# PEER stage: four fewer parked expert tiles, gates of the first four keys kept on chip, and earlier loads before the weighted sums

A Trainium2 kernel in raw Bass, reviewed for correctness before it was run.

## The reference

~~~python
import jax
import jax.numpy as jnp
from jax import lax
import numpy as np
D_MODEL = 1024
BATCH = 1
SEQ = 512
DEPTH = 1
CHUNK = 64
N_META = 16
Q_BLOCK = 128
A_HEADS = 8
A_HEAD_DIM = 64
A_KV_RANK = 128
IDX_HEADS = 8
IDX_DIM = 64
TOPK_MAX = 256
B_HEADS = 8
B_HEAD_DIM = 64
DECAY_LORA = 64
AAA_LORA = 64
GATE_LORA = 128
B_LNX_EPS = 64e-5
PEER_HEADS = 8
PEER_NKEYS = 128
PEER_QDIM = 256
PEER_HALF = PEER_QDIM // 2
PEER_TOPK = 16
PEER_EXPERTS = PEER_NKEYS * PEER_NKEYS
A_WIDTH = A_HEADS * A_HEAD_DIM
B_WIDTH = B_HEADS * B_HEAD_DIM
N_BRANCH = 2
A_SIZES = (A_WIDTH, A_KV_RANK, IDX_HEADS * IDX_DIM, IDX_DIM, IDX_HEADS)
B_SIZES = (B_WIDTH, B_WIDTH, B_WIDTH, DECAY_LORA, AAA_LORA, GATE_LORA)
B_COLS = sum(B_SIZES)
GATE_COLS = N_BRANCH * D_MODEL
IN_SIZES = A_SIZES + (B_COLS, GATE_COLS)
N_IN = sum(IN_SIZES)
LN_EPS = 1e-5
kernel_name = "hybrid_dsa_rwkv7_peer_block"
def _split(t, sizes):
    idx = np.cumsum(np.array(sizes))[:-1]
    return jnp.split(t, [int(i) for i in idx], axis=-1)
def _layernorm(x, g, b, eps=LN_EPS):
    xf = x.astype(jnp.float32)
    mu = jnp.mean(xf, axis=-1, keepdims=True)
    var = jnp.mean(jnp.square(xf - mu), axis=-1, keepdims=True)
    return ((xf - mu) * lax.rsqrt(var + eps) * g + b).astype(x.dtype)
def _rmsnorm(x, g, eps=1e-6):
    xf = x.astype(jnp.float32)
    return (xf * lax.rsqrt(jnp.mean(xf * xf, axis=-1, keepdims=True) + eps) * g).astype(x.dtype)
def _chunk_ids(n):
    t = jnp.arange(n, dtype=jnp.int32)
    return jnp.where(t < N_META, 0, 1 + (t - N_META) // CHUNK)
def _token_shift(p, mu):
    prev = jnp.pad(p, ((0, 0), (1, 0), (0, 0)))[:, :-1]
    return p + (prev - p) * mu
def _dsa_mixer(q, c_kv, q_idx, k_idx, w_idx, kv_norm_g, w_uk, w_uv, kidx_g, kidx_b, k_sel):
    Bn, T = q.shape[0], q.shape[1]
    c_kv = _rmsnorm(c_kv, kv_norm_g)
    k_idx = _layernorm(k_idx, kidx_g, kidx_b)
    q_abs = jnp.einsum('bthd,rhd->bthr', q, w_uk)
    cid = _chunk_ids(T)
    nblk = T // Q_BLOCK
    w_scale = (IDX_HEADS ** -0.5) * (IDX_DIM ** -0.5)
    att_scale = A_HEAD_DIM ** -0.5
    def blocks(a):
        return jnp.moveaxis(a.reshape((Bn, nblk, Q_BLOCK) + a.shape[2:]), 1, 0)
    def one_block(args):
        qa, qi, wi, qc = args
        logits = jnp.einsum('bqhd,bsd->bqhs', qi, k_idx).astype(jnp.float32)
        score = jnp.einsum('bqh,bqhs->bqs', wi.astype(jnp.float32) * w_scale, jax.nn.relu(logits))
        admissible = cid[None, :] <= qc[:, None]
        score = jnp.where(admissible[None], score, -jnp.inf)
        top_s, top_i = lax.top_k(score, k_sel)
        valid = jnp.isfinite(top_s)
        c_sel = jax.vmap(lambda c, i: c[i])(c_kv, top_i)
        s = jnp.einsum('bqhr,bqkr->bqhk', qa, c_sel).astype(jnp.float32) * att_scale
        s = jnp.where(valid[:, :, None, :], s, -jnp.inf)
        p = jax.nn.softmax(s, axis=-1).astype(c_sel.dtype)
        o_lat = jnp.einsum('bqhk,bqkr->bqhr', p, c_sel)
        return jnp.einsum('bqhr,rhd->bqhd', o_lat, w_uv)
    out = lax.map(one_block, (blocks(q_abs), blocks(q_idx), blocks(w_idx), cid.reshape(nblk, Q_BLOCK)))
    return jnp.moveaxis(out, 0, 1).reshape(Bn, T, A_WIDTH)
def _rwkv7_mixer(r, k, v, wl, al, gl, w0, w2, a0, a2, g2, k_k, k_a, r_k, lnx_g, lnx_b):
    Bn, T = r.shape[0], r.shape[1]
    H, N = B_HEADS, B_HEAD_DIM
    f32 = jnp.float32
    w_log = -jax.nn.softplus(-(w0 + jnp.tanh(wl) @ w2).astype(f32)) - 0.5
    decay = jnp.exp(-jnp.exp(w_log))
    a = jax.nn.sigmoid((a0 + al @ a2).astype(f32))
    g = jax.nn.sigmoid(gl) @ g2
    heads = lambda t: t.reshape(Bn, T, H, N).astype(f32)
    kk = heads(k * k_k)
    kk = kk * lax.rsqrt(jnp.sum(kk * kk, axis=-1, keepdims=True) + 1e-12)
    k = k * (1.0 + (a - 1.0) * k_a)
    rh, kh, vh, ah, dh = heads(r), heads(k), heads(v), heads(a), heads(decay)
    bh = kk * ah
    def step(S, inp):
        r_t, w_t, k_t, v_t, kk_t, b_t = inp
        sa = jnp.einsum('bhvk,bhk->bhv', S, -kk_t)
        S = S * w_t[:, :, None, :] + sa[..., None] * b_t[:, :, None, :] + v_t[..., None] * k_t[:, :, None, :]
        return S, jnp.einsum('bhvk,bhk->bhv', S, r_t)
    tm = lambda t: jnp.moveaxis(t, 1, 0)
    S0 = jnp.zeros((Bn, H, N, N), f32)
    _, y = lax.scan(step, S0, (tm(rh), tm(dh), tm(kh), tm(vh), tm(kk), tm(bh)))
    y = jnp.moveaxis(y, 0, 1)
    mu = jnp.mean(y, axis=-1, keepdims=True)
    var = jnp.mean(jnp.square(y - mu), axis=-1, keepdims=True)
    y = ((y - mu) * lax.rsqrt(var + B_LNX_EPS)).reshape(Bn, T, B_WIDTH) * lnx_g + lnx_b
    bonus = jnp.sum(rh * kh * r_k.reshape(H, N).astype(f32), axis=-1, keepdims=True) * vh
    y = (y + bonus.reshape(Bn, T, B_WIDTH)) * g
    return y.astype(r.dtype)
def _peer(x, wq, subkeys, u, v):
    Bn, T, D = x.shape
    n = Bn * T
    xf = x.reshape(n, D)
    q = (xf @ wq).reshape(n, PEER_HEADS, 2, PEER_HALF)
    s = jnp.einsum('nhpd,hpkd->nhpk', q, subkeys).astype(jnp.float32)
    s_top, i_top = lax.top_k(s, PEER_TOPK)
    cand = s_top[:, :, 0, :, None] + s_top[:, :, 1, None, :]
    cand_idx = i_top[:, :, 0, :, None] * PEER_NKEYS + i_top[:, :, 1, None, :]
    best_s, best_j = lax.top_k(cand.reshape(n, PEER_HEADS, -1), PEER_TOPK)
    expert = jnp.take_along_axis(cand_idx.reshape(n, PEER_HEADS, -1), best_j, axis=-1)
    gate = jax.nn.softmax(best_s, axis=-1)
    nblk = n // Q_BLOCK
    def one_block(args):
        xb, eb, gb = args
        h = jnp.einsum('nd,nhkd->nhk', xb, u[eb]).astype(jnp.float32)
        coef = (gb * jax.nn.gelu(h, approximate=False)).astype(xb.dtype)
        return jnp.einsum('nhk,nhkd->nd', coef, v[eb])
    out = lax.map(one_block, (xf.reshape(nblk, Q_BLOCK, D),
                              expert.reshape(nblk, Q_BLOCK, PEER_HEADS, PEER_TOPK),
                              gate.reshape(nblk, Q_BLOCK, PEER_HEADS, PEER_TOPK)))
    return out.reshape(Bn, T, D)
def setup_inputs(seed: int = 0) -> dict:
    key = jax.random.key(seed)
    ks = iter(jax.random.split(key, 40))
    f32 = jnp.float32
    L, D = DEPTH, D_MODEL
    beta = (8.0 * DEPTH) ** -0.25
    nrm = lambda shape, scale: jax.random.normal(next(ks), shape, f32) * scale
    uni = lambda shape: jax.random.uniform(next(ks), shape, f32)
    return {
        "x": nrm((BATCH, SEQ, D), 1.0),
        "meta": nrm((N_META, D), 1.0),
        "ln_in_g": 1.0 + nrm((D,), 0.02),
        "ln_in_b": nrm((D,), 0.02),
        "w_in": nrm((L, D, N_IN), D ** -0.5),
        "b_gate": nrm((L, GATE_COLS), 0.02),
        "a_kv_norm_g": 1.0 + nrm((L, A_KV_RANK), 0.02),
        "a_w_uk": nrm((L, A_KV_RANK, A_HEADS, A_HEAD_DIM), A_KV_RANK ** -0.5),
        "a_w_uv": nrm((L, A_KV_RANK, A_HEADS, A_HEAD_DIM), A_KV_RANK ** -0.5),
        "a_kidx_g": 1.0 + nrm((L, IDX_DIM), 0.02),
        "a_kidx_b": nrm((L, IDX_DIM), 0.02),
        "b_mu": uni((L, B_COLS)),
        "b_w0": -6.0 + 5.0 * uni((L, B_WIDTH)),
        "b_w2": nrm((L, DECAY_LORA, B_WIDTH), 0.1),
        "b_a0": nrm((L, B_WIDTH), 0.1),
        "b_a2": nrm((L, AAA_LORA, B_WIDTH), 0.1),
        "b_g2": nrm((L, GATE_LORA, B_WIDTH), GATE_LORA ** -0.5),
        "b_k_k": 0.85 + nrm((L, B_WIDTH), 0.02),
        "b_k_a": 1.0 + nrm((L, B_WIDTH), 0.02),
        "b_r_k": nrm((L, B_WIDTH), 0.1),
        "b_lnx_g": 1.0 + nrm((L, B_WIDTH), 0.02),
        "b_lnx_b": nrm((L, B_WIDTH), 0.02),
        "w_pa": nrm((L, A_WIDTH, D), beta * A_WIDTH ** -0.5),
        "w_pb": nrm((L, B_WIDTH, D), beta * B_WIDTH ** -0.5),
        "w_o": nrm((L, D, D), beta * D ** -0.5),
        "ln1_g": 1.0 + nrm((L, D), 0.02),
        "ln1_b": nrm((L, D), 0.02),
        "peer_wq": nrm((L, D, PEER_HEADS * PEER_QDIM), D ** -0.5),
        "peer_subkeys": nrm((L, PEER_HEADS, 2, PEER_NKEYS, PEER_HALF), PEER_HALF ** -0.5),
        "peer_u": nrm((L, PEER_EXPERTS, D), D ** -0.5),
        "peer_v": nrm((L, PEER_EXPERTS, D), beta),
        "ln2_g": 1.0 + nrm((L, D), 0.02),
        "ln2_b": nrm((L, D), 0.02),
    }
def reference(x, meta, ln_in_g, ln_in_b, w_in, b_gate, a_kv_norm_g, a_w_uk, a_w_uv, a_kidx_g, a_kidx_b,
              b_mu, b_w0, b_w2, b_a0, b_a2, b_g2, b_k_k, b_k_a, b_r_k, b_lnx_g, b_lnx_b,
              w_pa, w_pb, w_o, ln1_g, ln1_b, peer_wq, peer_subkeys, peer_u, peer_v, ln2_g, ln2_b):
    Bn, S, D = x.shape
    T = N_META + S
    T_pad = -(-T // Q_BLOCK) * Q_BLOCK
    k_sel = min(TOPK_MAX, S // 4)
    alpha = (2.0 * DEPTH) ** 0.25
    h = jnp.concatenate([jnp.broadcast_to(meta[None].astype(x.dtype), (Bn, N_META, D)), x,
                         jnp.zeros((Bn, T_pad - T, D), x.dtype)], axis=1)
    h = _layernorm(h, ln_in_g, ln_in_b)
    for l in range(DEPTH):
        p = h @ w_in[l]
        aq, ackv, aqi, aki, awi, bcols, gcols = _split(p, IN_SIZES)
        bcols = _token_shift(bcols, b_mu[l])
        br, bk, bv, bwl, bal, bgl = _split(bcols, B_SIZES)
        o_a = _dsa_mixer(aq.reshape(Bn, T_pad, A_HEADS, A_HEAD_DIM), ackv,
                         aqi.reshape(Bn, T_pad, IDX_HEADS, IDX_DIM), aki, awi,
                         a_kv_norm_g[l], a_w_uk[l], a_w_uv[l], a_kidx_g[l], a_kidx_b[l], k_sel)
        o_b = _rwkv7_mixer(br, bk, bv, bwl, bal, bgl, b_w0[l], b_w2[l], b_a0[l], b_a2[l], b_g2[l],
                           b_k_k[l], b_k_a[l], b_r_k[l], b_lnx_g[l], b_lnx_b[l])
        gates = jax.nn.sigmoid((gcols + b_gate[l]).astype(jnp.float32)).astype(h.dtype)
        mixed = gates[..., :D] * (o_a @ w_pa[l]) + gates[..., D:] * (o_b @ w_pb[l])
        h = _layernorm(alpha * h + mixed @ w_o[l], ln1_g[l], ln1_b[l])
        h = _layernorm(alpha * h + _peer(h, peer_wq[l], peer_subkeys[l], peer_u[l], peer_v[l]),
                       ln2_g[l], ln2_b[l])
    return h[:, N_META:T]
_drawn_inputs = setup_inputs
def setup_inputs(seed=0):
    import zlib
    import numpy as np
    out = dict(_drawn_inputs(seed))
    spreads = {}
    factors = {'b_gate': 7.603,
     'a_kv_norm_g': 6.764,
     'a_kidx_g': 4.771,
     'a_kidx_b': 5.097,
     'b_w2': 3.286,
     'b_a0': 3.575,
     'b_k_k': 5.366,
     'b_k_a': 4.524,
     'b_lnx_g': 4.699,
     'b_lnx_b': 4.804,
     'ln2_g': 2.907,
     'ln2_b': 2.743}
    for name, (base, spread) in spreads.items():
        noise = np.random.default_rng([zlib.crc32(name.encode()), seed]).standard_normal(out[name].shape)
        drawn = base * np.exp(spread * noise) if base else spread * noise
        out[name] = jnp.asarray(drawn.astype(out[name].dtype))
    for name, factor in factors.items():
        out[name] = (out[name] * factor).astype(out[name].dtype)
    return out
~~~

## The kernel before

This version passed the check below.

Parts that the change does not touch are left out, as marked.

~~~python
from contextlib import ExitStack
import numpy as np
import concourse.bass as bass
from concourse import mybir
F32 = mybir.dt.float32
BF16 = mybir.dt.bfloat16
F32R = mybir.dt.float32r
U32 = mybir.dt.uint32
ALU = mybir.AluOpType
ACT = mybir.ActivationFunctionType
AX = mybir.AxisListType
P = 128
D = 1024
KD = D // P
META, SEQ, CHUNK = 16, 512, 64
T = META + SEQ
NT = SEQ // P
HALF = T // 2
LN_EPS, RMS_EPS, KK_EPS, LNX_EPS = EPSILONS = 1e-5, 1e-6, 1e-12, 64e-5
ALPHA = 2.0 ** 0.25
HEADS, HD = 8, 64
PAIRS = HEADS * HD // P
KV = 128
TOPK = min(256, SEQ // 4)
ISCALE = HEADS ** -0.5 * HD ** -0.5
ASCALE = HD ** -0.5
EXPERT_KEYS, PEER_HEADS, PEER_TOPK = 128, 8, 16
LOT = 16
PICKS = PEER_HEADS * PEER_TOPK
DENSE = SEQ - P
LOTS = DENSE // LOT
BETWEEN = 16
PARKED = 4 * PEER_HEADS + BETWEEN + 2 * LOTS + 6
GATHER_RING = 8
MARK, FILL, LOW = -3.4e38, -3.3e38, -1.0e30
CT_QI, CT_KI, CT_CKV = 0, 4, 5
CT_R, CT_K, CT_V, CT_WA, CT_G = 6, 10, 14, 18, 19
CT_Q, CT_GATE = 20, 24
NCT = 40
PARTS = ((0, 0), (0, 1), (1, 0))
PW = T + 1
PARAMS = [("ln_in_g", 8), ("ln_in_b", 8), ("mu", 14), ("b_gate", 16), ("kv_g", 1), ("ki_g", 1), ("ki_b", 1),
          ("w0", 4), ("a0", 4), ("k_k", 4), ("k_a", 4), ("r_k", 4), ("lnx_g", 4), ("lnx_b", 4),
          ("ln1_g", 8), ("ln1_b", 8)]
PCOL, _n = {}, 0
for _name, _w in PARAMS:
    PCOL[_name] = _n
    _n += _w
NPARAM = _n
MASK_BELOW16, MASK_BELOW32, MASK_BELOW64, MASK_ABOVE16, MASK_ABOVE64, MASK_UPTO64, MASK_EYE = range(7)
TILES = [(0, META)] + [(META + P * i, P) for i in range(NT)]
WIDTH = [META + P * (i + 1) for i in range(NT)]
# ... lines 53 to 64 left out
def semaphores(nc, ctx, stage):
    made = []
    def sem(name):
        made.append(nc.alloc_semaphore(f"{stage}.{name}"))
# ... lines 69 to 74 left out
def build(nc, a, out):
    with ExitStack() as ctx:
        def sb(name, shape, dt=F32, at=None):
            return (at or ctx).enter_context(nc.sbuf_tensor(name, shape, dt))
        def semaphore(name, at=None):
            return (at or ctx).enter_context(nc.semaphore(name))
        ps = ctx.enter_context(nc.psum_tensor("ps", [P, 8, 512], F32))
# ... lines 82 to 91 left out
        dense = nc.dram_tensor("dense_gates", [LOTS, P, P * LOT], F32, kind="Internal").ap()
        gates_dram = nc.dram_tensor("branch_gates", [2 * KD, P, SEQ], F32, kind="Internal").ap()
        parked = nc.dram_tensor("parked_gelu", [PARKED, P, DENSE], F32, kind="Internal").ap()
# ... lines 95 to 119 left out
def project(nc, a, g):
# ... lines 121 to 124 left out
    PAIRS_ALL = NCT // 2
    KEPT = CT_GATE // 2
    INDEX = CT_R // 2
    OPERANDS = (CT_G + 1) // 2
    LOGITS_AFTER = (INDEX + 1, INDEX + 2, INDEX + 3, INDEX + 5)
    with ExitStack() as ctx:
        sb = lambda name, shape, dt=F32: ctx.enter_context(nc.sbuf_tensor(name, shape, dt))
# ... lines 132 to 162 left out
        TWO_BANKS = sum(HEADS for w in WIDTH if w <= 512)
# ... lines 164 to 235 left out
        def _(dve):
# ... lines 237 to 243 left out
            def moments(i):
# ... lines 245 to 248 left out
                settle()
                v_.bn_aggr(mv[0:n, i, :], stats[0:n, i, :, :]).then_inc(var_ready, 1)
            def normed(i):
                n = TILES[i][1]
# ... lines 253 to 407 left out
        def _(act):
            def high(s, j, landings, free=True):
                act.wait_ge(w_landed[j], landings * 16)
                if free:
                    act.wait_ge(tile_done, s - 1)
                nc.scalar.activation(w_hl[:, j, 0, :], w_staged[:, j, :], ACT.Copy).then_inc(w_high, 1)
            act.sem_inc(tile_read, 2)
            act.wait_ge(eps_made, len(EPSILONS))
# ... lines 416 to 421 left out
            def high_h(i):
                t0, n = TILES[i]
                act.wait_ge(hT_whole_v, i + 1)
                act.wait_ge(hT_whole_s, i + 1)
                nc.scalar.activation(hT_hl[:, 0, :, t0:t0 + n], whole[i % 2][:, :, 0:n], ACT.Copy).then_inc(hT_high, 1)
            def whole_h(i):
                n = TILES[i][1]
# ... lines 429 to 445 left out
            act.wait_ge(wiw_landed, 16)
            nc.scalar.activation(wi_hl[:, 0], wi_w[:, :, :], ACT.Copy).then_inc(wi_high, 1)
            whole_h(2)
            high_h(2)
# ... lines 450 to 463 left out
            def query_pair(i):
                for j in range(2):
                    high(i * 2 + (j + 2), j, i + 2)
                    act.wait_ge(tile_done, i * 2 + (j + 1))
                    nc.scalar.activation(p_all[:, i * 2 + j, 1 + META:PW], ps[:, 4 + 2 * j, :], ACT.Copy).then_inc(tile_read, 1)
            def gate_pair(i, with_next=True):
                for j in range(2):
# ... lines 471 to 481 left out
            def lows(first, last):
                for n in range(first, last):
# ... lines 484 to 489 left out
                    else:
                        nc.scalar.activation(in_halves(out_gate[:, c, :]), low_banks(n), ACT.Copy).then_inc(low_read, 1)
            def root_of(n, bank, scale, e):
                act.wait_ge(summed, (3, 2)[n])
# ... lines 494 to 504 left out
            act.wait_ge(wi_summed, 1)
            nc.scalar.activation(wi_by_head, ps[0:HEADS, 0, :], ACT.Copy).then_inc(wi_taken, 1)
            query_pair(1)
            pair(INDEX - 1)
# ... lines 509 to 686 left out
def attend(nc, a, g):
    ps, ident, p_all, attended, barred = g["ps"], g["ident"], g["p_all"], g["attended"], g["barred"]
    with ExitStack() as ctx:
        sb = lambda name, shape: ctx.enter_context(nc.sbuf_tensor(name, shape, F32))
# ... lines 691 to 756 left out
        def _(act):
            act.wait_ge(c_turned, 1)
            nc.scalar.activation(c_tok[:, 1:1 + NT, :], ps[:, 6, :].rearrange("p (b r) -> p b r", b=NT), ACT.Copy
                                 ).then_inc(c_copied, 1)
            nc.scalar.activation(c_tok[0:META, 0, :], ps[0:META, 7, 0:KV], ACT.Copy).then_inc(c_copied, 1)
            for h in range(HEADS):
                act.wait_ge(abs_done, h + 1)
                nc.scalar.activation(q_abs[:, h, :], ps[:, h % 4, :], ACT.Copy).then_inc(abs_copied, 1)
            def softmax(i, heads):
                for h in heads:
# ... lines 767 to 774 left out
            def take_lat(i, half):
# ... lines 776 to 778 left out
                nc.scalar.activation(lat[:, 4 * half:4 * half + 4, :], ps[:, 6, :].rearrange("p (h q) -> p h q", h=4),
                                     ACT.Copy).then_inc(lat_copied, 1)
            def take_out(i):
                act.wait_ge(out_done, i + 1)
                nc.scalar.activation(attended[:, :, P * i:P * (i + 1)], ps[:, 7, :].rearrange("p (j q) -> p j q", j=4),
                                     ACT.Copy).then_inc(out_copied, 1)
            softmax(0, range(HEADS))
            for i in range(NT):
                for u in range(units(i)):
# ... lines 788 to 790 left out
                    if n >= 3:
                        act.wait_ge(used, n - 2)
                    nc.scalar.activation(probT[0:m, n % 3, :], ps[0:m, 4 + n % 2, :], ACT.Copy).then_inc(turn_copied, 1)
                    if u:
                        softmax(i + 1, heads_at(i, u - 1))
# ... lines 796 to 891 left out
def scan_chunks(nc, a, g):
    ps = g["ps"]
    p_all, chunk_decay, masks = g["p_all"], g["chunk_decay"], g["masks"]
    with ExitStack() as ctx:
        sb = lambda name, shape: ctx.enter_context(nc.sbuf_tensor(name, shape, F32))
# ... lines 897 to 920 left out
        GRAMS = [(aT, bT, lambda d: [(low16, MASK_BELOW16), (low32, MASK_BELOW32), (low64, MASK_BELOW64)]),
# ... lines 922 to 925 left out
        NG = len(GRAMS)
        INV, EYE = "inv", "eye"
        STEPS = [(up16, low16, pw[0], "s", "copy", 0, 0),
# ... lines 929 to 942 left out
        THROUGH, X, U, S, Y = 3, 3, 5, 6, 7
# ... lines 944 to 1035 left out
        def _(act):
# ... lines 1037 to 1040 left out
            def take_y(tt):
                t0, n = TILES[tt]
                act.wait_ge(y_parts, 3 * tt + 1)
                nc.scalar.activation(aT[:, :, t0:t0 + n], ps[:, Y, :].rearrange("p (j t) -> p j t", j=PAIRS)[:, :, 0:n],
                                     ACT.Copy).then_inc(y_read, 1)
            for tt, (t0, n) in enumerate(TILES):
                w = min(n, CHUNK)
                past = chunks_of(tt - 1) if tt else []
                for i, (dst, bank) in enumerate(((v_tok, 0), (k_tok, 1), (b_tok, 2))):
                    act.wait_ge(turned, 3 * tt + i + 1)
                    nc.scalar.activation(dst[0:n, tt % 2, :], ps[0:n, bank, :], ACT.Copy).then_inc(tok_copied, 1)
                for i, (_, _, dst, engine, _, _, _) in enumerate(steps_of(tt)):
                    if engine == "s":
# ... lines 1054 to 1253 left out
def join(nc, a, g):
# ... lines 1255 to 1257 left out
    with ExitStack() as ctx:
        sb = lambda name, shape: ctx.enter_context(nc.sbuf_tensor(name, shape, F32))
# ... lines 1260 to 1288 left out
        def _(act):
# ... lines 1290 to 1292 left out
            def root_of(i):
                act.wait_ge(var_ready, i + 1)
                nc.scalar.activation(std[:, i:i + 1], mv[:, i, 1:2], ACT.Sqrt, bias=eps[:, 0:1]).then_inc(std_ready, 1)
            root_of(0)
            for i in range(NT):
# ... lines 1298 to 1352 left out
        def _(dve):
# ... lines 1354 to 1361 left out
            def take_branch(n):
                if n % KD == 0:
                    dve.wait_ge(gates_landed[n // KD], 16)
                dve.wait_ge(branch_done, n + 1)
                v_.tensor_tensor(gate(n), ps[:, 4 + n % 4, :], gate(n), ALU.mult).then_inc(branch_read, 1)
            take_branch(0)
            take_branch(1)
# ... lines 1369 to 1383 left out
            def mix(c):
                dve.wait_ge(branch_read, KD + c + 1)
                v_.tensor_tensor(gate(c), gate(c), gate(KD + c), ALU.add).then_inc(mixed_ready, 1)
            for c in range(KD):
                take_branch(KD + c)
# ... lines 1389 to 1397 left out
            for i in range(NT):
# ... lines 1399 to 1406 left out
                settle()
                v_.bn_aggr(mv[:, i, :], stats[:, i, :, :]).then_inc(var_ready, 1)
                dve.wait_ge(std_ready, i + 1)
                put(v_.reciprocal(rstd[:, i:i + 1], std[:, i:i + 1]))
# ... lines 1411 to 1437 left out
def peer(nc, a, g, out):
    ps, ident, h1T, h_hl, dense, parked = g["ps"], g["ident"], g["h1T"], g["h_hl"], g["dense"], g["parked"]
    h_tok, gathering, eps = g["h_tok"], g["gathering"], g["eps"]
    NP = PEER_HEADS * PEER_TOPK
    K = PEER_TOPK
    PER_HEAD = 6
    QUERIES = 2 * PEER_HEADS
    TOPK_TILES = PEER_HEADS * PER_HEAD
    FIRST_LOT = TOPK_TILES + BETWEEN
    TILES_A_LOT = 2
    FIRST_BEHIND = FIRST_LOT + LOTS * TILES_A_LOT
    GATES_AT = BETWEEN - 4
    FOUR = 4
    FOURS = LOTS * LOT // FOUR
    PARTS3 = 3
    RING = 4
    BY_POOL = FIRST_LOT
    DEEP = 2 * RING
    LOOP, COEFS, HLS = 8, 4, 3
    TILES_D = DENSE // P
    FRESH = EXPERT_KEYS - PARKED
    LEAD = 2
    V_AT, U_AT, s = {}, {}, QUERIES + PARKED
    for k in range(EXPERT_KEYS):
        if k + LEAD < EXPERT_KEYS and k + LEAD >= PARKED:
            U_AT[k + LEAD] = s
            s += 1
        V_AT[k] = s
        s += 1
    STREAMED = s
    BEHIND = PARKED - (4 * PEER_HEADS + BETWEEN + 2 * LOTS)
    DOTS_A_LOT, DOTS_BEHIND = 2, 3
    used_behind = [DOTS_A_LOT * LOTS + DOTS_BEHIND * (n + 1) for n in range(BEHIND)]
    EARLY = used_behind[-1]
    A_PARKED = 1.1
    BEFORE_FRESH = EARLY + int(A_PARKED * PARKED)
    used_by = [EARLY + int(A_PARKED * (k + 1)) if k < PARKED else
               min(2 * PICKS, BEFORE_FRESH + -(-(2 * PICKS - BEFORE_FRESH) * (k + 1 - PARKED) // (FRESH - HLS)))
               for k in range(EXPERT_KEYS)]
    DOTTED = next(k for k in range(EXPERT_KEYS) if used_by[k] >= PICKS)
    used_by[DOTTED] = PICKS
    def expert_of(s):
        return s // PER_HEAD * (PER_HEAD - 2) + (s % PER_HEAD - 2) if s < TOPK_TILES else s - QUERIES
    def place_of(s):
        return s % RING if s < QUERIES + PARKED else (s - QUERIES - PARKED + RING) % DEEP
    def before_in_place(s):
        return s - DEEP if s >= QUERIES + PARKED + DEEP else max(
            n for n in range(QUERIES + PARKED) if n < s and n % RING == place_of(s))
    landings = {}
    for s in range(STREAMED):
        landings[s] = 1 + sum(place_of(n) == place_of(s) for n in range(s))
    def freed_by(s):
        s -= RING
        if s < QUERIES + PARKED:
            return "tile", s + 2
        for k in V_AT:
            if V_AT[k] == s:
                return "sum", k + 1
            if U_AT.get(k) == s:
                return "tile", QUERIES + k + 2
    def source(s):
        for at, table in ((V_AT, a["v"]), (U_AT, None)):
            for k, n in at.items():
                if n == s:
                    return a["stream"][QUERIES + k] if table is None else table[k]
    with ExitStack() as ctx:
        sb = lambda name, shape, dt=F32, at=ctx: at.enter_context(nc.sbuf_tensor(name, shape, dt))
        sem = semaphores(nc, ctx, "peer")
        staged = sb("w_staged", [P, RING, KD * P])
        w_hl = sb("w_hl", [P, RING, 2, KD * P], F32R)
        free = h1T.rearrange("p k t -> p (k t)")
        act_out = free[:, 2048:3072].rearrange("p (j t) -> p j t", j=2)
        qT = free[:, 3072:4096].rearrange("p (j t) -> p j t", j=2)
        stage = [staged[:, j, :] for j in range(RING)] + [free[:, 1024 * j:1024 * (j + 1)] for j in (1, 3, 0, 2)]
        top = sb("top", [P, 2, NT, K])
        top_at = sb("top_at", [P, 2, NT, K], U32)
        keys = sb("keys", [P, 2, NT, K])
        best = sb("best6", [P, NT, K])
        best_at = sb("best_at", [P, NT, K], U32)
        split_at = sb("split_at", [P, 2, NT, K], U32)
        place = sb("place", [P, 2, NT, K])
        picks = sb("picks", [P, 3, NT, NP])
        gateT = sb("gateT", [P, DENSE])
        gate_parts = sb("gate_parts", [P, FOURS, PARTS3, FOUR], BF16)
        picks_b = sb("picks_b", [P, 2, DENSE], BF16)
        small = sb("small", [P, NT * PEER_HEADS])
        count16, count128 = sb("count16", [P, K]), sb("count128", [P, P, 2], BF16)
        with ExitStack() as first:
            sub_keys = sb("sub_keys", [P, 2 * PEER_HEADS, P], at=first)
            s_head = sb("s_head", [P, 2, 2, NT, P], at=first)
            cand = sb("cand", [P, NT, K * K], at=first)
            is_place = sb("is_place", [P, 2, NT, K, K], at=first)
        with ExitStack() as second:
            lot = sb("lot", [P, 2, P, LOT], at=second)
            hot1 = sb("hot1", [P, RING, PARTS3, 2, P, 2], BF16, at=second)
            hot2 = sb("hot2", [P, RING, 2, P, 2], BF16, at=second)
            is_key = sb("is_key", [P, 2, 2, P, 2], BF16, at=second)
        with ExitStack() as third:
            gates = sb("gates", [P, 2, LOTS, LOOP * LOT], at=third)
            coef_hl = sb("coef_hl", [P, HLS, 2, DENSE], F32R, at=third)
            coefs = sb("coef", [P, COEFS, DENSE], at=third)
            coef = [coefs[:, j, :] for j in range(COEFS)]
            stats, mv, std, rstd = (sb("stats2", [P, NT, 2, 6], at=third), sb("mv2", [P, NT, 2], at=third),
                                    sb("std2", [P, NT], at=third), sb("rstd2", [P, NT], at=third))
        g_row, b_row = g["rows_g"][:, 0, :], g["rows_g"][:, 1, :]
        g2_row, b2_row = staged[:, 0, :], staged[:, 1, :]
        rows_landed, rows_order = sem("rows_landed"), sem("rows_order")
        landed = [sem(f"w_landed{j}") for j in range(DEEP)]
        h_high, h_low = sem("h_high"), sem("h_low")
        w_high, w_low, late_low = sem("w_high"), sem("w_low"), sem("late_low")
        tile_done, gelu_made = sem("tile_done"), sem("gelu_made")
        act_parked = [sem(f"act_parked{j}") for j in range(2)]
        keys_landed, counted = sem("sub_keys_landed"), sem("counted")
        q_copied, s_done, s_copied, topped = (sem(n) for n in ("q_copied", "s_done", "s_copied", "topped"))
        order_sem, softmax_sem = sem("dve_order6"), sem("softmax_order")
        lowered, raised, gates_ready, picks_turned, picks_copied = (
            sem(n) for n in ("lowered", "raised", "gates_ready", "picks_turned", "picks_copied"))
        gate_split, compared = sem("gate_split"), sem("compared")
        hot_ready, four_done, four_copied = sem("hot_ready"), sem("four_done"), sem("four_copied")
        lot_stored = [sem(f"lot_stored{j}") for j in range(2)]
        act_landed = [sem(f"act_landed{j}") for j in range(COEFS)]
        gates_landed = [sem(f"gates_landed{j}") for j in range(2)]
        coef_high, coef_low, weighed, sum_done = sem("coef_high"), sem("coef_low"), sem("weighed"), sem("sum_done")
        ln_order, var_ready, std_ready, row_landed, ready = (
            sem(n) for n in ("dve_order7", "var2", "std2_ready", "row2_landed", "out_ready"))
        few_gelu, few_weighed = sem("few_gelu"), sem("few_weighed")
        stored = sem("out_stored")
        block = ctx.enter_context(nc.Block())
        tile_bank = lambda n, is_query: n % 2 if is_query else 2 + n % 2
        @block.sync
        def _(sp):
            def load(s, j):
                sp.dma_start(staged[:, j % RING, :], a["stream"][s]).then_inc(landed[j % RING], 16)
            def load_late(s):
                j = place_of(s)
                if j < RING:
                    sp.wait_ge(late_low, before_in_place(s) - BY_POOL + 1)
                elif s >= QUERIES + PARKED + DEEP:
                    sp.wait_ge(late_low, s - DEEP - BY_POOL + 1)
                sp.dma_start(stage[j], source(s) if s >= QUERIES + PARKED else a["stream"][s]).then_inc(landed[j], 16)
            def load_from(first, end):
                for s in range(first, min(end, STREAMED)):
                    load_late(s)
            def load_gates(i):
                if i >= 2:
                    sp.wait_ge(weighed, LOOP * (i - 1))
                sp.dma_start(gates[:, i % 2], dense[:, :, LOOP * LOT * i:LOOP * LOT * (i + 1)].rearrange("l p k -> p l k")
                             ).then_inc(gates_landed[i % 2], 16)
            def load_parked(k):
                if k >= COEFS:
                    sp.wait_ge(coef_low, k - COEFS + 1)
                sp.wait_ge(act_parked[k % 2], 16 * (k // 2 + 2))
                sp.dma_start(coef[k % COEFS], parked[k]).then_inc(act_landed[k % COEFS], 16)
            for j in range(RING):
                load(j, j)
            sp.dma_start(g_row, a["ln1_g"].partition_broadcast(P)).then_inc(rows_landed, 16)
            sp.dma_start(b_row, a["ln1_b"].partition_broadcast(P)).then_inc(rows_landed, 16)
            sp.dma_start(sub_keys[:, :, :], a["sub_keys"]).then_inc(keys_landed, 16)
            with sp.Fori(0, BY_POOL // 8) as i:
                for j in range(8):
                    sp.wait_ge(w_low, i * 8 + (j + 1))
                    load(i * 8 + (j + RING), j)
            for n in range(LOTS):
                if n == LOTS - 2:
                    load_from(QUERIES + PARKED, QUERIES + PARKED + 3)
                first = FIRST_LOT + TILES_A_LOT * n + RING
                load_from(first, min(first + TILES_A_LOT, QUERIES + PARKED))
                sp.wait_ge(four_copied, 4 * (n + 1))
                sp.dma_start(dense[n], lot[:, n % 2, :, :].rearrange("p k n -> p (k n)")).then_inc(lot_stored[n % 2], 16)
            load_from(FIRST_BEHIND + RING, QUERIES + PARKED)
            for j in range(2):
                sp.wait_ge(lot_stored[j], 16 * (LOTS // 2))
            load_gates(0)
            for k in range(COEFS):
                load_parked(k)
            for j in range(2):
                sp.wait_ge(act_parked[j], 16 * (PARKED // 2 + 1))
            load_from(QUERIES + PARKED + 3, QUERIES + PARKED + DEEP)
            for k in range(EXPERT_KEYS):
                if k + LEAD in U_AT:
                    load_from(U_AT[k + LEAD] + DEEP, U_AT[k + LEAD] + DEEP + 1)
                load_from(V_AT[k] + DEEP, V_AT[k] + DEEP + 1)
                if k == 1:
                    load_gates(1)
                if k % LOOP == LOOP - 3 and LOOP < k < EXPERT_KEYS - LOOP:
                    load_gates(k // LOOP + 1)
                if k + COEFS < PARKED:
                    load_parked(k + COEFS)
            sp.wait_ge(late_low, STREAMED - BY_POOL)
            sp.dma_start(g2_row, a["ln2_g"].partition_broadcast(P)).then_inc(row_landed, 16)
            sp.dma_start(b2_row, a["ln2_b"].partition_broadcast(P)).then_inc(row_landed, 16)
            for t in range(NT):
                sp.wait_ge(ready, t + 1)
                sp.dma_start(out[0, P * t:P * (t + 1), :], h_tok[:, t, :]).then_inc(stored, 16)
            sp.wait_ge(stored, 16 * NT)
        @block.gpsimd
        def _(pool):
            nc.gpsimd.iota(count16[:, :], [[1, K]], 0, 0, allow_small_or_imprecise_dtypes=True).then_inc(counted, 1)
            nc.gpsimd.iota(count128[:, :, :], [[1, P], [0, 2]], 0, 0, allow_small_or_imprecise_dtypes=True).then_inc(counted, 1)
            def low(s, j):
                pool.wait_ge(w_high, s + 1)
                nc.gpsimd.tensor_tensor(w_hl[:, j % RING, 1, :], staged[:, j % RING, :],
                                        w_hl[:, j % RING, 0, :].bitcast(F32), ALU.subtract).then_inc(w_low, 1)
            with pool.Fori(0, BY_POOL // 8) as i:
                for j in range(8):
# ... lines 1643 to 1647 left out
        def _(act):
# ... lines 1649 to 1653 left out
            def high(s, j, landings, free=True):
                act.wait_ge(landed[j % RING], landings * 16)
                if free:
                    act.wait_ge(tile_done, s - 2)
                nc.scalar.activation(w_hl[:, j % RING, 0, :], staged[:, j % RING, :], ACT.Copy).then_inc(w_high, 1)
            def gelu(s, n, m, turn, bank):
                act.wait_ge(tile_done, s + 2)
# ... lines 1661 to 1664 left out
            for k in range(KD):
                nc.scalar.activation(h_hl[:, 0, k, :], h1T[:, k, :], ACT.Copy).then_inc(h_high, 1)
                if k == 3:
                    high(0, 0, 1, free=False)
# ... lines 1669 to 1671 left out
            with act.Fori(0, PEER_HEADS // 2) as i:
                for j in range(2 * PER_HEAD):
                    r, m = j // PER_HEAD, j % PER_HEAD
                    high(i * (2 * PER_HEAD) + (j + 3), j + 3, i * 3 + ((j + 3) // RING + 1))
                    if m < 2:
                        act.wait_ge(tile_done, i * (2 * PER_HEAD) + (j + 2))
                        nc.scalar.activation(qT[:, m, :], ps[:, tile_bank(m, True), :], ACT.Copy).then_inc(q_copied, 1)
                        continue
                    n = 4 * r + m - 2
                    gelu(i * (2 * PER_HEAD) + j, i * 8 + n, n, i * 4 + (n // 2 + 1), tile_bank(n, False))
                    if m == 3:
                        act.wait_ge(topped, i * 2 + (r + 1))
                        for x in range(2):
                            act.wait_ge(s_done, i * 4 + (2 * r + x + 1))
                            nc.scalar.activation(s_head[:, r, x], ps[:, 4 + 2 * r + x, :].rearrange("p (t k) -> p t k", t=NT),
                                                 ACT.Copy).then_inc(s_copied, 1)
            def high_of(s):
                if s < STREAMED:
                    what, n = freed_by(s)
                    act.wait_ge(landed[place_of(s)], 16 * landings[s])
                    act.wait_ge(tile_done if what == "tile" else sum_done, n)
                    nc.scalar.activation(w_hl[:, s % RING, 0, :], stage[place_of(s)], ACT.Copy).then_inc(w_high, 1)
            def expert(s, behind=False):
                high_of(s + 3)
                n = expert_of(s)
                gelu(s, n, n, n // 2 + 1, n % 2 if behind else tile_bank(n, False))
            for j in range(BETWEEN):
                expert(TOPK_TILES + j)
                if j == GATES_AT - 3:
                    act.wait_ge(lowered, 1)
                    nc.scalar.activation(picks[:, 2], picks[:, 2], ACT.Exp).then_inc(raised, 1)
            def copy(n, q):
                act.wait_ge(four_done, 4 * n + q + 1)
                nc.scalar.activation(lot[:, n % 2, :, FOUR * q:FOUR * (q + 1)].rearrange("p k n -> p n k"),
                                     ps[:, 4 + q, :].rearrange("p (n k) -> p n k", n=FOUR), ACT.Copy
                                     ).then_inc(four_copied, 1)
            for n in range(LOTS):
                if n >= 2:
                    act.wait_ge(lot_stored[n % 2], 16 * (n // 2))
                s = FIRST_LOT + TILES_A_LOT * n
                expert(s)
                copy(n, 0)
                copy(n, 1)
                expert(s + 1)
                copy(n, 2)
                copy(n, 3)
            for s in range(FIRST_BEHIND, QUERIES + PARKED):
                expert(s, behind=True)
            def high_coef(k):
                act.wait_ge(weighed, k + 1)
                if k >= HLS:
                    act.wait_ge(sum_done, k - HLS + 1)
                nc.scalar.activation(coef_hl[:, k % HLS, 0, :], coef[k % COEFS], ACT.Copy).then_inc(coef_high, 1)
            for k in range(EXPERT_KEYS):
                if k >= PARKED:
                    act.wait_ge(tile_done, QUERIES + k + 2)
                    act.wait_ge(coef_low, k - COEFS + 1)
                    nc.scalar.activation(coef[k % COEFS], ps[:, k % 2, 0:DENSE], ACT.Gelu).then_inc(gelu_made, 1)
                high_coef(k)
                if k + LEAD in U_AT:
                    high_of(U_AT[k + LEAD] + 3)
                high_of(V_AT[k] + 3)
                if k == DOTTED:
                    act.wait_ge(gathering["used"], PICKS)
                    nc.scalar.activation(gathering["hidden"][:, :], gathering["hidden"][:, :], ACT.Gelu).then_inc(few_gelu, 1)
            for t in range(NT):
                act.wait_ge(var_ready, t + 1)
                nc.scalar.activation(std[:, t:t + 1], mv[:, t, 1:2], ACT.Sqrt, bias=eps[:, 0:1]).then_inc(std_ready, 1)
        @block.tensor
        def _(pe):
            pe.sem_inc(tile_done, 1)
            def tile(s, j, bank, width, low, before, first=False):
# ... lines 1744 to 1747 left out
                for k in range(KD):
                    if first:
                        pe.wait_ge(h_low, k + 1)
                    for part in range(2):
                        nc.tensor.matmul(ps[:, bank, 0:width], w_hl[:, j % RING, 0, P * k:P * (k + 1)],
                                         h_hl[:, part, k, lo:SEQ], start=(k == 0 and part == 0), stop=False)
                pe.wait_ge(*low)
# ... lines 1755 to 1782 left out
            for j in range(BETWEEN):
                if j == GATES_AT:
                    pe.wait_ge(s_copied, QUERIES + 4)
                    pe.wait_ge(gates_ready, 1)
                    for x in range(3):
# ... lines 1788 to 1792 left out
            def four(u):
                q = u % 4
                if u >= 4:
                    pe.wait_ge(four_copied, u - 3)
                pe.wait_ge(hot_ready, u + 1)
                for n in range(FOUR):
# ... lines 1799 to 1812 left out
            def sums(k, tiles=range(TILES_D)):
# ... lines 1814 to 1816 left out
                if k == 0:
                    pe.wait_ge(four_copied, FOURS)
                    pe.wait_ge(gelu_made, PARKED - BEHIND + 2)
                for t in tiles:
                    for n, (c, v) in enumerate(((0, 0), (0, 1), (1, 0))):
# ... lines 1822 to 1835 left out
        def _(dve):
# ... lines 1837 to 1907 left out
            v_.scalar_tensor_tensor(gathering["index"][:, :], picks[:, 0, 0, :], float(EXPERT_KEYS), picks[:, 1, 0, :],
                                    ALU.mult, ALU.add).then_inc(gathering["picked"], 1)
            v_.tensor_copy(small[:, :], gate[:, :, 0]).then_inc(softmax_sem, 1)
            dve.wait_ge(softmax_sem, 1)
            wide = small[:, :].unsqueeze(2).broadcast_to([P, NT * PEER_HEADS, K])
            v_.tensor_tensor(gate, gate, wide, ALU.subtract).then_inc(lowered, 1)
            dve.wait_ge(raised, 1)
            v_.tensor_reduce(small[:, :], gate, AX.X, ALU.add).then_inc(softmax_sem, 1)
            dve.wait_ge(softmax_sem, 2)
            v_.reciprocal(small[:, :], small[:, :]).then_inc(softmax_sem, 1)
            dve.wait_ge(softmax_sem, 3)
            v_.tensor_tensor(gate, gate, wide, ALU.mult).then_inc(gates_ready, 1)
            dve.wait_ge(gates_ready, 1)
            v_.tensor_copy(gathering["gate"][:, :], picks[:, 2, 0, :]).then_inc(softmax_sem, 1)
            for x in range(3):
                dve.wait_ge(picks_turned, x + 1)
# ... lines 1924 to 1932 left out
            def four(u):
                r, now = u % RING, slice(FOUR * u, FOUR * (u + 1))
                count = count128[:, :, :].unsqueeze(1).broadcast_to([P, 2, P, 2])
                pairs = lambda x: picks_b[:, x, now].rearrange("p (m n) -> p m n", n=2).unsqueeze(2).broadcast_to([P, 2, P, 2])
                if u >= RING:
                    dve.wait_ge(four_done, u - RING + 1)
                v_.tensor_tensor(is_key[:, u % 2], count, pairs(0), ALU.is_equal).then_inc(compared, 1)
                v_.tensor_tensor(hot2[:, r], count, pairs(1), ALU.is_equal)
# ... lines 1941 to 1946 left out
            def low(s):
                if s < STREAMED:
                    dve.wait_ge(w_high, s + 1)
                    v_.tensor_tensor(w_hl[:, s % RING, 1, :], stage[place_of(s)],
                                     w_hl[:, s % RING, 0, :].bitcast(F32), ALU.subtract).then_inc(late_low, 1)
            low(BY_POOL)
            for n in range(LOTS):
                four(4 * n)
                four(4 * n + 1)
                low(BY_POOL + TILES_A_LOT * n + 1)
                four(4 * n + 2)
                four(4 * n + 3)
                low(BY_POOL + TILES_A_LOT * (n + 1))
                for x in range(DOTS_A_LOT * n, DOTS_A_LOT * (n + 1)):
                    dot_rows(nc, dve, h_tok, gathering, x)
            for n in range(BEHIND):
                low(FIRST_BEHIND + n + 1)
                for x in range(used_behind[n] - DOTS_BEHIND, used_behind[n]):
                    dot_rows(nc, dve, h_tok, gathering, x)
            def weigh(k):
                if k % LOOP == 0:
                    dve.wait_ge(gates_landed[k // LOOP % 2], 16 * (k // LOOP // 2 + 1))
                if k < PARKED:
                    dve.wait_ge(act_landed[k % COEFS], 16 * (k // COEFS + 1))
                else:
                    dve.wait_ge(gelu_made, k + 3)
                x = coef[k % COEFS].rearrange("p (l n) -> p l n", l=LOTS)
                at = LOT * (k % LOOP)
                v_.tensor_tensor(x, x, gates[:, k // LOOP % 2, :, at:at + LOT], ALU.mult).then_inc(weighed, 1)
            def low_coef(k):
                dve.wait_ge(coef_high, k + 1)
                v_.tensor_tensor(coef_hl[:, k % HLS, 1, :], coef[k % COEFS],
                                 coef_hl[:, k % HLS, 0, :].bitcast(F32), ALU.subtract).then_inc(coef_low, 1)
            for k in range(EXPERT_KEYS):
                weigh(k)
                if k + LEAD in U_AT:
                    low(U_AT[k + LEAD] + 1)
                low(V_AT[k] + 1)
                low_coef(k)
                for n in range(used_by[k - 1] if k else EARLY, used_by[k]):
                    if n < PICKS:
                        dot_rows(nc, dve, h_tok, gathering, n)
                        continue
                    if n == PICKS:
                        dve.wait_ge(few_gelu, 1)
                        v_.tensor_tensor(gathering["hidden"][:, :], gathering["hidden"][:, :], gathering["gate"][:, :],
                                         ALU.mult).then_inc(few_weighed, 1)
                        v_.tensor_scalar(h_tok[:, 0, :], h_tok[:, 0, :], ALPHA, None, ALU.mult).then_inc(few_weighed, 1)
# ... lines 1995 to 1998 left out
            def normed(t):
                dve.wait_ge(std_ready, t + 1)
                put(v_.reciprocal(rstd[:, t:t + 1], std[:, t:t + 1]))
                settle()
                put(v_.tensor_scalar(h_tok[:, t, :], h_tok[:, t, :], mv[:, t, 0:1], rstd[:, t:t + 1],
                                     ALU.subtract, ALU.mult))
                settle()
# ... lines 2006 to 2009 left out
            for t in range(NT):
# ... lines 2011 to 2018 left out
                settle()
                v_.bn_aggr(mv[:, t, :], stats[:, t, :, :]).then_inc(var_ready, 1)
                if t == 1:
                    dve.wait_ge(row_landed, 32)
# ... lines 2023 to 2025 left out
_OUT_SHAPE = (1, SEQ, D)
def lay_out(v):
    w = v["w_in"][0]
    A = HEADS * HD
# ... lines 2030 to 2058 left out
def kernel(**inputs):
# ... lines 2060 to 2063 left out
    for name, x in lay_out({k: np.asarray(x) for k, x in inputs.items()}).items():
        arrays[f"in_{name}"] = np.ascontiguousarray(x)
        args[name] = nc.dram_tensor(f"in_{name}", x.shape, mybir.dt.from_np(x.dtype), kind="ExternalInput").ap()
    out = nc.dram_tensor("out_0", _OUT_SHAPE, F32, kind="ExternalOutput").ap()
# ... lines 2068 to 2070 left out
~~~

## The change

The change shortens the wait between the last gate lot and the first weighted sum of the PEER stage. ScalarE copies the gates of the first four expert keys out of each lot into the spent `picks` buffer, so the first `weigh` calls need no round trip through `dense`. The parked GELU tiles and the weight tiles for the staging ring are loaded earlier; `coefs` moves past the memory of `lot`, `hot1`, `hot2` and `is_key` so that its loads can start while lots are still being built. `PARKED` drops from 102 to 98, leaving two tiles behind the lots and 30 computed fresh.

~~~diff
--- before.py
+++ after.py
@@ -29,9 +29,9 @@
 PICKS = PEER_HEADS * PEER_TOPK
 DENSE = SEQ - P
 LOTS = DENSE // LOT
 BETWEEN = 16
-PARKED = 4 * PEER_HEADS + BETWEEN + 2 * LOTS + 6
+PARKED = 4 * PEER_HEADS + BETWEEN + 2 * LOTS + 2
 GATHER_RING = 8
 MARK, FILL, LOW = -3.4e38, -3.3e38, -1.0e30
 CT_QI, CT_KI, CT_CKV = 0, 4, 5
 CT_R, CT_K, CT_V, CT_WA, CT_G = 6, 10, 14, 18, 19
@@ -1453,8 +1453,9 @@
     RING = 4
     BY_POOL = FIRST_LOT
     DEEP = 2 * RING
     LOOP, COEFS, HLS = 8, 4, 3
+    ON_CHIP = 4
     TILES_D = DENSE // P
     FRESH = EXPERT_KEYS - PARKED
     LEAD = 2
     V_AT, U_AT, s = {}, {}, QUERIES + PARKED
@@ -1516,8 +1517,9 @@
         best_at = sb("best_at", [P, NT, K], U32)
         split_at = sb("split_at", [P, 2, NT, K], U32)
         place = sb("place", [P, 2, NT, K])
         picks = sb("picks", [P, 3, NT, NP])
+        first_gates = picks[:, :, :, :].rearrange("p x t n -> p (x t n)").rearrange("p (l k) -> p l k", l=LOTS)
         gateT = sb("gateT", [P, DENSE])
         gate_parts = sb("gate_parts", [P, FOURS, PARTS3, FOUR], BF16)
         picks_b = sb("picks_b", [P, 2, DENSE], BF16)
         small = sb("small", [P, NT * PEER_HEADS])
@@ -1534,12 +1536,13 @@
             is_key = sb("is_key", [P, 2, 2, P, 2], BF16, at=second)
         with ExitStack() as third:
             gates = sb("gates", [P, 2, LOTS, LOOP * LOT], at=third)
             coef_hl = sb("coef_hl", [P, HLS, 2, DENSE], F32R, at=third)
+            stats, mv, std, rstd = (sb("stats2", [P, NT, 2, 6], at=third), sb("mv2", [P, NT, 2], at=third),
+                                    sb("std2", [P, NT], at=third), sb("rstd2", [P, NT], at=third))
+            sb("beside", [P, 192], at=third)
             coefs = sb("coef", [P, COEFS, DENSE], at=third)
             coef = [coefs[:, j, :] for j in range(COEFS)]
-            stats, mv, std, rstd = (sb("stats2", [P, NT, 2, 6], at=third), sb("mv2", [P, NT, 2], at=third),
-                                    sb("std2", [P, NT], at=third), sb("rstd2", [P, NT], at=third))
         g_row, b_row = g["rows_g"][:, 0, :], g["rows_g"][:, 1, :]
         g2_row, b2_row = staged[:, 0, :], staged[:, 1, :]
         rows_landed, rows_order = sem("rows_landed"), sem("rows_order")
         landed = [sem(f"w_landed{j}") for j in range(DEEP)]
@@ -1560,8 +1563,9 @@
         coef_high, coef_low, weighed, sum_done = sem("coef_high"), sem("coef_low"), sem("weighed"), sem("sum_done")
         ln_order, var_ready, std_ready, row_landed, ready = (
             sem(n) for n in ("dve_order7", "var2", "std2_ready", "row2_landed", "out_ready"))
         few_gelu, few_weighed = sem("few_gelu"), sem("few_weighed")
+        first_kept = sem("first_kept")
         stored = sem("out_stored")
         block = ctx.enter_context(nc.Block())
         tile_bank = lambda n, is_query: n % 2 if is_query else 2 + n % 2
         @block.sync
@@ -1599,21 +1603,23 @@
                     load(i * 8 + (j + RING), j)
             for n in range(LOTS):
                 if n == LOTS - 2:
                     load_from(QUERIES + PARKED, QUERIES + PARKED + 3)
+                    for k in range(COEFS):
+                        load_parked(k)
                 first = FIRST_LOT + TILES_A_LOT * n + RING
                 load_from(first, min(first + TILES_A_LOT, QUERIES + PARKED))
                 sp.wait_ge(four_copied, 4 * (n + 1))
                 sp.dma_start(dense[n], lot[:, n % 2, :, :].rearrange("p k n -> p (k n)")).then_inc(lot_stored[n % 2], 16)
             load_from(FIRST_BEHIND + RING, QUERIES + PARKED)
+            load_from(QUERIES + PARKED + RING, QUERIES + PARKED + DEEP)
             for j in range(2):
                 sp.wait_ge(lot_stored[j], 16 * (LOTS // 2))
+            sp.wait_ge(first_kept, LOTS)
             load_gates(0)
-            for k in range(COEFS):
-                load_parked(k)
             for j in range(2):
                 sp.wait_ge(act_parked[j], 16 * (PARKED // 2 + 1))
-            load_from(QUERIES + PARKED + 3, QUERIES + PARKED + DEEP)
+            load_from(QUERIES + PARKED + 3, QUERIES + PARKED + RING)
             for k in range(EXPERT_KEYS):
                 if k + LEAD in U_AT:
                     load_from(U_AT[k + LEAD] + DEEP, U_AT[k + LEAD] + DEEP + 1)
                 load_from(V_AT[k] + DEEP, V_AT[k] + DEEP + 1)
@@ -1707,15 +1713,19 @@
                                      ).then_inc(four_copied, 1)
             for n in range(LOTS):
                 if n >= 2:
                     act.wait_ge(lot_stored[n % 2], 16 * (n // 2))
+                    act.wait_ge(first_kept, n - 1)
                 s = FIRST_LOT + TILES_A_LOT * n
                 expert(s)
                 copy(n, 0)
                 copy(n, 1)
                 expert(s + 1)
                 copy(n, 2)
                 copy(n, 3)
+                act.wait_ge(four_copied, 4 * (n + 1))
+                nc.scalar.activation(first_gates[:, n, :].rearrange("p (k t) -> p k t", k=ON_CHIP), lot[:, n % 2, 0:ON_CHIP, :],
+                                     ACT.Copy).then_inc(first_kept, 1)
             for s in range(FIRST_BEHIND, QUERIES + PARKED):
                 expert(s, behind=True)
             def high_coef(k):
                 act.wait_ge(weighed, k + 1)
@@ -1963,17 +1973,20 @@
                 low(FIRST_BEHIND + n + 1)
                 for x in range(used_behind[n] - DOTS_BEHIND, used_behind[n]):
                     dot_rows(nc, dve, h_tok, gathering, x)
             def weigh(k):
-                if k % LOOP == 0:
+                if k == 0:
+                    dve.wait_ge(first_kept, LOTS)
+                if k == ON_CHIP or k and k % LOOP == 0:
                     dve.wait_ge(gates_landed[k // LOOP % 2], 16 * (k // LOOP // 2 + 1))
                 if k < PARKED:
                     dve.wait_ge(act_landed[k % COEFS], 16 * (k // COEFS + 1))
                 else:
                     dve.wait_ge(gelu_made, k + 3)
                 x = coef[k % COEFS].rearrange("p (l n) -> p l n", l=LOTS)
                 at = LOT * (k % LOOP)
-                v_.tensor_tensor(x, x, gates[:, k // LOOP % 2, :, at:at + LOT], ALU.mult).then_inc(weighed, 1)
+                gate = first_gates if k < ON_CHIP else gates[:, k // LOOP % 2]
+                v_.tensor_tensor(x, x, gate[:, :, at:at + LOT], ALU.mult).then_inc(weighed, 1)
             def low_coef(k):
                 dve.wait_ge(coef_high, k + 1)
                 v_.tensor_tensor(coef_hl[:, k % HLS, 1, :], coef[k % COEFS],
                                  coef_hl[:, k % HLS, 0, :].bitcast(F32), ALU.subtract).then_inc(coef_low, 1)
~~~

## The check

The check is the build for the chip, then a run in the instruction-level simulator with its race detector on. The run must end, and the outputs must be finite and agree with the reference within bounds. The ways it can end:

A. it passes
B. a data race: two accesses to the same memory (SBUF, PSUM or DRAM) that nothing orders, a PSUM bank conflict among them
C. a semaphore race: a wait that different increments can meet, or an increment or clear that is not ordered with a wait and can change what the wait sees
D. deadlock or hang: instructions wait on each other for ever, whether the build finds the cycle, the simulator stops, or the run times out
E. NaN or inf turns up in an output or on the way
F. wrong values: finite, but they differ from the reference by more than the check allows
G. a read of memory that was never written or still holds another tile's data, or an access out of bounds
H. the build refuses the kernel: no space, an operand or instruction that the hardware rules do not allow, or a check of the builder such as low-precision accumulation
I. the chip stops the program with an error

## The review, before the run

The riskiest point is memory: `load_parked(0..3)` now runs at lot 22, while the `second` buffers are live.
- `second`, bytes per partition: `lot` 16384, `hot1` 12288, `hot2` 4096, `is_key` 2048. They end at 34816.
- `third`: `gates` 24576, `coef_hl` 9216, `stats`/`mv`/`std`/`rstd` 192+32+16+16, `beside` 768. By these sizes alone `coefs` therefore starts at 34816, exactly past `is_key`.
- Alignment padding could only move `coefs` further up.
- `stats` and its companions now lie over `is_key`, which only DVE uses, much earlier.

`first_gates` over `picks`.
- Sizes agree: 3·4·128 = 1536 = 24·64.
- The last visible readers are the PE transposes (`picks_turned`) and DVE's copy to `gathering["gate"]`. Both precede DVE's `four(0)`.
- ACT writes lot 0's part after `four_done`, which follows `hot_ready`. The chain holds.
- Layout: `lot[:, n % 2, 0:ON_CHIP, :]` is key by token. `weigh` reads `at = LOT * (k % LOOP)` for k < 4, the same order. All 1536 elements are written before `dve.wait_ge(first_kept, LOTS)` passes.

Reuse of `lot`.
- The copy reads after `four_copied >= 4*(n+1)`.
- Lot n overwrites lot n-2 after `first_kept >= n-1` and the store wait.
- `load_gates(0)` covers `lot` and waits for both `lot_stored` semaphores and `first_kept >= 24`. `load_gates(1)` reaches `hot1`; SP has already seen `four_copied` 96.

Stream indices with `QUERIES + PARKED` = 114.
- The lot loop loads up to 113 at n = 22. The n = 23 range and `load_from(116, 114)` are empty.
- Tiles 114 to 116 go to places 4 to 6 at n = 22, before ACT needs 114 in `expert(111)`.
- Tiles 118 to 121 go to places 0 to 3, last used by 112, 113, 110 and 111. The waits are `late_low` 49, 50, 47 and 48, reached by `low(113)` at the latest.
- Tile 117 goes over `act_out` and still waits for `act_parked` 16·50, which is one initial increment (inferred) plus 49 stores per parity.
- DVE's lows run 111, 112, 113, 114 and then `low(115)` at k = 0, with no gap. ACT's highs reach 116 in `expert(113)` and 117 at k = 0.

Deadlock.
- SP's new waits for `low(112)` and `low(113)` depend on tiles loaded at n = 22.
- DVE's `weigh(0..3)` needs only `first_kept` and the parked loads. `gates_landed[0]` is first needed at k = 4.
- `load_parked(4)` needs `coef_low` 1, which needs neither gates nor tile 117. No cycle appears.

Gate waits: k = 4 waits for 16 on buffer 0, k = 8 for 16 on buffer 1, k = 16 for 32 on buffer 0. `load_gates(2)` waits for `weighed` 8, so keys 4 to 7 are finished with buffer 0.

Parked and fresh boundary.
- `PARKED - BEHIND + 2` is still 98, so banks 2 and 3 are drained before the sums.
- Key 98 has the same residue mod 4 as 102. ACT's `tile_done` and `gelu_made` formulas follow k.
- `used_by` gives `EARLY` 54 and `DOTTED` 67. Row 128 comes at k = 68, after the ACT GELU at 67. All 256 are used by k = 124.

`parked` loads: one store per parity is in flight, so `16 * (k // 2 + 2)` names the right store. Each `coef` slot is refilled only after `coef_low`.

Numerics: the first four keys get the same fp32 gates by a copy instead of through DRAM.

Least trust: SBUF space. The `third` region grows by 752 bytes to 40960. Visible peer tensors take about 105 KB, and a guess at the outer ones brings the total near 208 KiB. The Trainium skill's "SBUF — State Buffer" gives roughly that as usable after the DMA scratch. The outer allocations are not shown, so this cannot be closed exactly. The PE waits for the behind tiles are hidden too, but the formulas around them are generic.

A 0.83, B 0.05, C 0.01, D 0.03, E 0.005, F 0.02, G 0.01, H 0.04, I 0.005.
Forecast: A.

## The result

The version passed the check. It also gave the right result on a Trainium2 chip.

## An earlier try

An earlier version of this change failed with a data race:

~~~text
RaceCondition: Single-core race (core 0)
WRITE(gates) without proper synchronization with prior op READ(lot) which is Activation instruction #867, but this WRITE is only synchronized with Activation instructions through #866. The current op is SDMA packets on HWDGE queue of SP (qSPDynamicHW) engines 0,1,2,3,4,5,6,7,8,9,10,11,12,13,14,15 (#211 on engine 0).
Prior Instruction I-10020 : ACT Activation wait:S[peer.four_copied]>=96 out=[dt.float32@picks_set+1472:[[1536, 128], [1, 64]]] in=[dt.float32@lot_set+2048:[[4096, 128], [1, 64]], 0, 1, 0] func=ActivationFunctionType.Copy  update:S[peer.first_kept]++1
Current Instruction I-7287 :  SP DMACopy wait:S[peer.lot_stored1]>=192 out=[dt.float32@gates_set:[[6144, 128], [128, 24], [1, 128]]] in=[dt.float32@dense_gates_set:[[2048, 128], [262144, 24], [1, 128]]] queue=qSPDynamicHW mode=Copy oob_is_err=True cce_op=AluOpType.bypass single_packet=False ant_dge_precooked=True  update:S[peer.gates_landed0]+=16
~~~

From that version to this one:

~~~diff
--- before.py
+++ after.py
@@ -1608,18 +1608,19 @@
                         load_parked(k)
                 first = FIRST_LOT + TILES_A_LOT * n + RING
                 load_from(first, min(first + TILES_A_LOT, QUERIES + PARKED))
                 sp.wait_ge(four_copied, 4 * (n + 1))
                 sp.dma_start(dense[n], lot[:, n % 2, :, :].rearrange("p k n -> p (k n)")).then_inc(lot_stored[n % 2], 16)
             load_from(FIRST_BEHIND + RING, QUERIES + PARKED)
             load_from(QUERIES + PARKED + RING, QUERIES + PARKED + DEEP)
             for j in range(2):
                 sp.wait_ge(lot_stored[j], 16 * (LOTS // 2))
+            sp.wait_ge(first_kept, LOTS)
             load_gates(0)
             for j in range(2):
                 sp.wait_ge(act_parked[j], 16 * (PARKED // 2 + 1))
             load_from(QUERIES + PARKED + 3, QUERIES + PARKED + RING)
             for k in range(EXPERT_KEYS):
                 if k + LEAD in U_AT:
                     load_from(U_AT[k + LEAD] + DEEP, U_AT[k + LEAD] + DEEP + 1)
                 load_from(V_AT[k] + DEEP, V_AT[k] + DEEP + 1)
                 if k == 1:
~~~

## Which parts matter

Each of these was run through the same check:

- the change without its part at lines 1711 to 1718 (from `s = FIRST_LOT + TILES_A_LOT * n`) of the kernel before: deadlocked ("DeadlockException: Deadlock detected! / simulate(): machine quiescent with 6 timeline(s) still parked — deadlock: /   core 0 I-14500: parked on SemWait { wait: SyncWait { sync_type: semaphore, id: 156, ant_name: Some("peer.coef_low"), wait_mode: sem_ge_imm, wait_value: Some(1), wait_reg: None }, receive_overhead_ns: 12 }")
- the change without its part at lines 1967 to 1975 (from `if k % LOOP == 0:`) of the kernel before: passed the check

## Why

The best-evidenced place is `load_gates(0)`. It writes `gates`, which shares memory with `lot`. In the earlier try the waits just before it were those for `lot_stored`. Each store of a lot waits with `sp.wait_ge(four_copied, 4 * (n + 1))`, so SP knew that `copy(n, 3)` had finished. The ACT copy into `first_gates` stands after that copy and raises only `first_kept`, so nothing told SP that this read had ended.

The race message fits by count. Its output `picks_set+1472` is 23·64, so it is lot 23. Its input `lot_set+2048` is slot 1, since one slot is 128·16 = 2048 elements. Its wait is `four_copied` 96 = 4·24. The load fills elements 0 to 3071 of `gates`, which cover elements 2048 to 2111 of `lot` if both regions start at one address; the message itself shows that they overlap. `sp.wait_ge(first_kept, LOTS)` is the only difference between the failing version and this one.

`first_kept` has one visible source, the ACT copy, and three waiters. SP and DVE wait for 24, which is one increment for each of 24 lots. ACT waits for n - 1 before it refills a `lot` slot, which counts lots 0 to n - 2.

The run without the part from `s = FIRST_LOT + TILES_A_LOT * n` removed the source and deadlocked. In DVE's order, `weigh(0)` stands before `low_coef(0)`, the first increment of `coef_low`. `weigh(0)` cannot pass `dve.wait_ge(first_kept, LOTS)`, so a wait for `coef_low` 1 stays unmet. The message prints one of six parked waits and not its engine. SP's visible wait for that value, in `load_parked(4)`, stands after SP's own `first_kept` wait. A wait in the omitted PE lines is therefore likelier; this is inferred. Whether that run kept ACT's `first_kept` wait is not clear from the line range.

Values: the run without the `weigh` part read the first four keys from `gates` again and passed. Both sources therefore give results within bounds, and the on-chip read is not needed for correctness. In this version `if k == ON_CHIP or k and k % LOOP == 0:` puts the wait for buffer 0 before its first read, at key 4.

Early `coef` loads: per partition, `second` is 16384 + 12288 + 4096 + 2048 = 34816 bytes. In `third`, 24576 + 9216 + 256 + 768 come before `coefs`, also 34816. Without `sb("beside", [P, 192], at=third)`, `coefs` would by these sizes alone start at 34048, inside the second half of `is_key`, which DVE still writes when `load_parked` runs at lot 22. That would most likely be a data race; not run.

`picks`: DVE's last visible use, the copy into `gathering["gate"]`, and its waits on `picks_turned` precede `four(0)`. ACT writes `first_gates` only after copies that depend on `four_done`.

Not settled, because not run: whether ACT's waits on `four_copied` and `first_kept` are each needed, and any other value of `PARKED` together with this change. The pass shows that SBUF has room, but not how much is left.

## On a chip

One right result on a Trainium2 chip is shown, so nothing seen contradicts the simulator. Right values do not prove the order, and how often it ran is not shown. The Trainium skill's "VectorE: DVE Perf Modes" reports stale same-engine reads on silicon where no semaphore stands between; here `act.wait_ge(four_copied, 4 * (n + 1))` stands before the read of `lot`, by the code.

## The review in hindsight

The forecast was right. The step that decided it was "`load_gates(0)` covers `lot` and waits for both `lot_stored` semaphores and `first_kept >= 24`." The earlier try shows that the `lot_stored` waits alone would have been a race. The review named the overlap and the wait, but did not say that this wait is the only thing covering the new read, because the store waits only for `four_copied`.

Placing `coefs` at 34816, "exactly past `is_key`", was another step the forecast rested on, and its sum of the sizes holds.

One number is wrong: "The `third` region grows by 752 bytes to 40960." By the sizes alone, the old region was 24576 + 9216 + 6144 + 256 = 40192 bytes, so the growth is 768, the size of `beside`. This did not affect the verdict. The place it trusted least, SBUF space, was closed by the pass; the allocations that would have settled it are left out above.

## What to carry to other kernels

When a change adds a reader to a buffer, find every later writer of that memory, including tensors under other names, and check that its wait covers the new reader's completion. Waits on the older readers can still be met while the new read is in flight, as the race in the earlier try shows. When a new semaphore has one source and several waiters, compare each waiter's count with the source's trips: the run without the source deadlocked.
